# A change to a kernel

A Trainium2 kernel in Tile. Each change is traced through the code before it is run; then its result is given, and at the end why.

## The inputs

From the reference program:

~~~python
D_MODEL = 1024
BATCH = 1
SEQ = 512
DEPTH = 2
N_RET_HEADS = 4
RET_HEAD_DIM = 128
RET_WIDTH = N_RET_HEADS * RET_HEAD_DIM
POOL_WINDOWS = (2, 4, 8, 16)
POOL_GROUP_DIM = 128
POOL_WIDTH = len(POOL_WINDOWS) * POOL_GROUP_DIM
MIX_WIDTH = RET_WIDTH + POOL_WIDTH
IN_WIDTH = 4 * RET_WIDTH + POOL_WIDTH
CHUNK = 128
ROPE_BASE = 10000.0
CONV_WIDTH = 31
D_FF = -(-8 * D_MODEL // (3 * 256)) * 256
EPS = 1e-6
N_EVEN = (DEPTH + 1) // 2
N_ODD = DEPTH // 2
kernel_name = "retention_pool_conformer_hybrid"
_drawn_inputs = setup_inputs
def setup_inputs(seed: int = 0) -> dict:
    key = jax.random.key(seed)
    ks = jax.random.split(key, 24)
    f32 = jnp.float32
    def dense(k, shape, fan_in):
        return jax.random.normal(k, shape, f32) * (fan_in ** -0.5)
    def gain(k, shape):
        return 1.0 + 0.05 * jax.random.normal(k, shape, f32)
    def bias(k, shape):
        return 0.01 * jax.random.normal(k, shape, f32)
    return {
        "x": jax.random.normal(ks[0], (BATCH, SEQ, D_MODEL), f32),
        "positions": jnp.broadcast_to(jnp.arange(SEQ, dtype=jnp.int32), (BATCH, SEQ)),
        "mixer_norm_g": gain(ks[1], (DEPTH, D_MODEL)),
        "ffn_norm_g": gain(ks[2], (DEPTH, D_MODEL)),
        "final_norm_g": gain(ks[3], (D_MODEL,)),
        "ret_w_in": dense(ks[4], (N_EVEN, D_MODEL, IN_WIDTH), D_MODEL),
        "ret_norm_g": gain(ks[5], (N_EVEN, RET_WIDTH)),
        "pool_w": dense(ks[6], (N_EVEN, len(POOL_WINDOWS), POOL_GROUP_DIM, POOL_GROUP_DIM), POOL_GROUP_DIM),
        "pool_scale": gain(ks[7], (N_EVEN, POOL_WIDTH)),
        "mix_w_out": dense(ks[8], (N_EVEN, MIX_WIDTH, D_MODEL), MIX_WIDTH),
        "conv_w_pw1": dense(ks[9], (N_ODD, D_MODEL, 2 * D_MODEL), D_MODEL),
        "conv_b_pw1": bias(ks[10], (N_ODD, 2 * D_MODEL)),
        "conv_w_dw": dense(ks[11], (N_ODD, CONV_WIDTH, D_MODEL), CONV_WIDTH),
        "conv_b_dw": bias(ks[12], (N_ODD, D_MODEL)),
        "conv_ln_g": gain(ks[13], (N_ODD, D_MODEL)),
        "conv_ln_b": bias(ks[14], (N_ODD, D_MODEL)),
        "conv_w_pw2": dense(ks[15], (N_ODD, D_MODEL, D_MODEL), D_MODEL),
        "conv_b_pw2": bias(ks[16], (N_ODD, D_MODEL)),
        "ffn_w_gate": dense(ks[17], (DEPTH, D_MODEL, D_FF), D_MODEL),
        "ffn_w_up": dense(ks[18], (DEPTH, D_MODEL, D_FF), D_MODEL),
        "ffn_w_down": dense(ks[19], (DEPTH, D_FF, D_MODEL), D_FF),
    }
def setup_inputs(seed=0):
    import zlib
    import numpy as np
    out = dict(_drawn_inputs(seed))
    spreads = {}
    factors = {'ret_norm_g': 2.747,
     'conv_b_pw1': 8.0,
     'conv_b_dw': 6.593,
     'conv_ln_b': 22.095,
     'conv_b_pw2': 8.0,
     'pool_scale': 2.719,
     'conv_ln_g': 3.551}
    for name, (base, spread) in spreads.items():
        noise = np.random.default_rng([zlib.crc32(name.encode()), seed]).standard_normal(out[name].shape)
        drawn = base * np.exp(spread * noise) if base else spread * noise
        out[name] = __import__('jax').numpy.asarray(drawn.astype(out[name].dtype))
    for name, factor in factors.items():
        out[name] = (out[name] * factor).astype(out[name].dtype)
    return out
~~~

## The kernel

This version passes the check below. Parts that the changes do not touch are left out, as marked.

~~~python
from contextlib import ExitStack
import numpy as np
import concourse.bass as bass
import concourse.tile as tile
from concourse import mybir
from concourse._compat import with_exitstack
F32 = mybir.dt.float32
F32R = mybir.dt.float32r
I32 = mybir.dt.int32
AF = mybir.ActivationFunctionType
ALU = mybir.AluOpType
PSUM = bass.MemoryType.PSUM
P = 128
D = 1024
S = 512
KT = D // P
NT = S // P
H = 4
DFF = 2816
FT = DFF // P
FH = FT // 2
CW = 31
EPS = 1e-6
CHUNK = 2048
AHEAD = 1
WARM = 10
FULL = slice(0, S)
NDVE = 2
HALVES = (slice(0, S // 2), slice(S // 2, S))
_VEC = {}
# ... lines 31 to 35 left out
NVEC = _at
_CON = {}
# ... lines 38 to 41 left out
NCON = _at
TWO_PI = 6.283185307179586476925286766559
S1 = 2048.0
MAGIC = 12582912.0
# ... lines 46 to 51 left out
    for _ in range(n):
# ... lines 53 to 65 left out
def trunk(ctx: ExitStack, tc: tile.TileContext, a: dict):
    nc = tc.nc
    const = ctx.enter_context(tc.tile_pool(name="const", bufs=1))
    res = ctx.enter_context(tc.tile_pool(name="res", bufs=1))
    wp = ctx.enter_context(tc.tile_pool(name="wp", bufs=AHEAD + 1))
    xp = ctx.enter_context(tc.tile_pool(name="xp", bufs=1))
    wk = ctx.enter_context(tc.tile_pool(name="wk", bufs=2))
    sm = ctx.enter_context(tc.tile_pool(name="sm", bufs=2))
    pmm = ctx.enter_context(tc.tile_pool(name="pmm", bufs=3, space=PSUM))
    paux = ctx.enter_context(tc.tile_pool(name="paux", bufs=2, space=PSUM))
    vec = const.tile([P, NVEC], F32, name="vec")
    con = const.tile([P, NCON], F32, name="con")
    vg = const.tile([P, KT], F32, name="vg")
    def V(name, i=0, n=1):
        o, _ = _VEC[name]
        return vec[:, o + i:o + i + n]
    def C(name, i=0, n=None):
        o, w = _CON[name]
        return con[:, o + i:o + i + (w if n is None else n)]
    warm = sm.tile([P, 1], F32, tag="warm", name="warm", bufs=1)
# ... lines 86 to 89 left out
    ones = C("ones")
    zero = wk.tile([P, S], mybir.dt.bfloat16, tag="act", name="zero")
    nc.vector.memset(zero, 0.0)
    idle = paux.tile([P, S], F32, tag="aux", name="ps_idle")
    for _ in range(WARM):
# ... lines 95 to 103 left out
        for half in range(2):
# ... lines 105 to 109 left out
    def start_load():
        i = state["started"]
        if i >= len(plan):
            return
        state["started"] += 1
        name, j, kt, c = plan[i]
        raw = wp.tile([P, CHUNK], F32, tag="wr", name=f"wr{i}", bufs=AHEAD + 1)
        if i == 0:
            for k in range(KT):
                s = slice(k * c, (k + 1) * c)
                nc.sync.dma_start(X[:, k, :], xT[k])
                nc.sync.dma_start(raw[:, s], a[name][j][:, s])
            nc.sync.dma_start(con, a["con"])
        else:
            pieces = 4 if i == 1 else 1
            step = kt * c // pieces
            for k in range(pieces):
                s = slice(k * step, (k + 1) * step)
                nc.sync.dma_start(raw[:, s], a[name][j][:, s])
        raws[i] = raw
    def split_load(pieces=1):
        i = state["next"]
        if i >= len(plan):
            return
        if i not in raws:
            start_load()
        state["next"] += 1
        name, j, kt, c = plan[i]
        n = kt * c
        raw = raws.pop(i)
        wh = wp.tile([P, CHUNK], F32R, tag="wh", name=f"wh{i}")
        wl = wp.tile([P, CHUNK], F32R, tag="wl", name=f"wl{i}")
        ready[(name, j)] = (wh[:, :n].rearrange("p (k c) -> p k c", c=c),
                            wl[:, :n].rearrange("p (k c) -> p k c", c=c))
        pieces = KT if i == 0 else 4 if i == 1 else pieces
        step = n // pieces
        for k in range(pieces):
            s = slice(k * step, (k + 1) * step)
            nc.scalar.copy(wh[:, s], raw[:, s])
            nc.vector.tensor_tensor(wl[:, s], raw[:, s], wh[:, s].bitcast(F32), ALU.subtract)
            if i == 0:
                norm_input(k, vg[:, k:k + 1], None, xin)
            yield
    def chunk(name, j, ahead=AHEAD):
        i = state["used"]
        assert plan[i][:2] == (name, j), (plan[i], name, j)
        state["used"] += 1
        while state["next"] <= min(i + ahead, len(plan) - 1):
            for _ in split_load():
                pass
        return ready.pop((name, j))
    def mm3(out, wh, wl, xh, xl, start, stop):
        nc.tensor.matmul(out, lhsT=wh, rhs=xh, start=start, stop=False)
        nc.tensor.matmul(out, lhsT=wh, rhs=xl, start=False, stop=False)
        nc.tensor.matmul(out, lhsT=wl, rhs=xh, start=False, stop=stop)
    def feature_major(ps, wh, wl, xh, xl, cols=FULL, between={}):
        for k in range(KT):
            if k in between:
                between[k]()
            for i in range(2):
                c = slice(i * P, (i + 1) * P)
                mm3(ps[:, i, cols], wh[:, k, c], wl[:, k, c], xh[k][:, cols], xl[k][:, cols], k == 0, k == KT - 1)
    def split_scaled(h, l, src, scale):
        nc.scalar.activation(h, src, AF.Identity, scale=scale)
        nc.vector.scalar_tensor_tensor(l, src, scale, h.bitcast(F32), ALU.mult, ALU.subtract)
    def split(h, l, src):
        nc.scalar.copy(h, src)
        nc.vector.tensor_tensor(l, src, h.bitcast(F32), ALU.subtract)
    X = res.tile([P, KT, S], F32, name="X")
    xT = a["xT"].rearrange("(k p) s -> k p s", p=P)
    xin = None
    xgh = [None] * KT
    xgl = [None] * KT
    def norm_input(k, gain, acc, pool=None):
        pool = pool or xp
        xgh[k] = pool.tile([P, S], F32R, tag=f"xgh{k}", name=f"xgh{k}")
        xgl[k] = pool.tile([P, S], F32R, tag=f"xgl{k}", name=f"xgl{k}")
        split_scaled(xgh[k], xgl[k], X[:, k, :], gain)
        if acc is not None:
            square(k, acc)
    def square(k, acc):
        if k == 0:
            nc.scalar.activation(acc, X[:, 0, :], AF.Square)
        else:
            sq = wk.tile([P, S], F32, tag="sq", name=f"sq{k}")
            nc.scalar.activation(sq, X[:, k, :], AF.Square)
            nc.vector.tensor_tensor(acc, acc, sq, ALU.add)
    def rsqrt(v, n, tag):
        y = sm.tile([P, n], F32, tag=f"rs_y{tag}", name="rs_y")
        t = sm.tile([P, n], F32, tag=f"rs_t{tag}", name="rs_t")
        hv = sm.tile([P, n], F32, tag=f"rs_h{tag}", name="rs_h")
        half = sm.tile([P, n], I32, tag=f"rs_i{tag}", name="rs_i")
        nc.vector.tensor_single_scalar(half, v.bitcast(I32), 1, ALU.logical_shift_right)
        nc.vector.tensor_scalar(y.bitcast(I32), half, -1.0, float(0x5F3759DF), ALU.mult, ALU.add)
        nc.vector.tensor_scalar_mul(hv, v, -0.5)
        for _ in range(3):
            nc.vector.tensor_tensor(t, y, y, ALU.mult)
            nc.vector.tensor_tensor(t, t, hv, ALU.mult)
            nc.vector.scalar_tensor_tensor(y, t, 1.5, y, ALU.add, ALU.mult)
        return y
    def token_sums(acc, cols=FULL):
        ps = paux.tile([P, S], F32, tag="aux", name="ps_ms")
        n = (cols.stop - cols.start) // P
        for t in range(n):
            at = cols.start + t * P
            nc.tensor.matmul(ps[:, t:t + 1], lhsT=acc[:, at:at + P], rhs=ones, start=True, stop=True)
        return ps[:, :n]
    def spread(v, name, out=None):
        n = v.shape[1]
        ps = paux.tile([P, S], F32, tag="aux", name=f"ps_{name}")
        for t in range(n):
            nc.tensor.matmul(ps[:, t * P:(t + 1) * P], lhsT=v[:, t:t + 1].to_broadcast([P, P]),
                             rhs=ident, start=True, stop=True)
        if out is None:
            out = wk.tile([P, n * P], F32, tag=f"bc_{name}", name=f"bc_{name}", bufs=1)
        nc.scalar.copy(out, ps[:, :n * P])
        return out
    def inv_rms(acc, cols=FULL, out=None):
        ps = token_sums(acc, cols)
        n = ps.shape[1]
        v = sm.tile([P, n], F32, tag=f"ms{n}", name="ms")
        nc.vector.tensor_scalar(v, ps, 1.0 / D, EPS, ALU.mult, ALU.add)
        r = rsqrt(v, n, f"a{n}")
        return r, spread(r, "rms", out)
    def new_acc():
        return wk.tile([P, S], F32, tag="acc", name="acc", bufs=1)
    def pair(name):
        return pmm.tile([P, 2, S], F32, tag="mm", name=name)
    def add_residual(j, ps, gain=None, acc=None, bias=None):
        xx = X[:, 2 * j:2 * j + 2, :]
        if bias is None:
            nc.vector.tensor_tensor(xx, ps, xx, ALU.add)
        else:
            for i in range(2):
                nc.vector.scalar_tensor_tensor(X[:, 2 * j + i, :], ps[:, i, :], bias(2 * j + i),
                                               X[:, 2 * j + i, :], ALU.add, ALU.add)
        if acc is not None:
            for i in range(2):
# ... lines 248 to 250 left out
                else:
                    square(k, acc)
    def both(ap):
        return ap.unsqueeze(1).to_broadcast([P, 2, S])
    def mixer():
        nonlocal xin
        with ExitStack() as m:
            mx = m.enter_context(tc.tile_pool(name="mx", bufs=1, reuse_waits="tile"))
            xin = mx
            acc = new_acc()
            wh0, wl0 = chunk("w_qk", 0)
            HP, HS = P // 2, S // 2
            posi = mx.tile([P, HS], I32, tag="u", name="posi")
            for i in range(2):
                nc.sync.dma_start(posi[i * HP:(i + 1) * HP], a["pos"][i * HS:(i + 1) * HS].partition_broadcast(HP))
            nc.sync.dma_start(vec, a["vec"])
            qk = [xp.tile([P, S], F32, tag=f"xgh{i}", name=f"qk{i}") for i in range(8)]
            pss = [pair("ps_qk0")]
            feature_major(pss[0], wh0, wl0, xgh, xgl)
            for k in range(KT):
                square(k, acc)
            rtok, rb = inv_rms(acc)
            ang = mx.tile([P, HS], F32, tag="win", name="ang", bufs=2)
            kq = mx.tile([P, HS], F32, tag="win", name="kq", bufs=2)
            cosr = mx.tile([P, S], F32, name="cosr")
            sinr = mx.tile([P, S], F32, name="sinr")
            nc.vector.tensor_copy(ang, posi)
            nc.vector.tensor_scalar_mul(ang, ang, C("invf"))
            for scale, bits, n in ((S1, 5, 10), (1.0, 12, 4)):
                nc.vector.tensor_scalar(kq, ang, 1.0 / (TWO_PI * scale), MAGIC, ALU.mult, ALU.add)
                nc.vector.tensor_scalar_sub(kq, kq, MAGIC)
                for c in _parts(bits, n):
                    nc.vector.scalar_tensor_tensor(ang, kq, -c * scale, ang, ALU.mult, ALU.add)
            nc.vector.tensor_scalar(ang, ang, 3.1415925, -3.1415925, ALU.min, ALU.max)
            nc.scalar.activation(kq, ang, AF.Abs)
            nc.vector.tensor_scalar(kq, kq, -1.0, TWO_PI / 4, ALU.mult, ALU.add)
            for src in range(2):
                ps_, ts_ = slice(src * HP, (src + 1) * HP), slice(src * HS, (src + 1) * HS)
                for dst in range(2):
                    pd = slice(dst * HP, (dst + 1) * HP)
                    nc.scalar.activation(cosr[pd, ts_], kq[ps_], AF.Sin)
                    nc.scalar.activation(sinr[pd, ts_], ang[ps_], AF.Sin, scale=1.0 - 2.0 * dst)
            nc.vector.tensor_tensor(cosr, cosr, rb, ALU.mult)
            nc.vector.tensor_tensor(sinr, sinr, rb, ALU.mult)
            for j in range(4):
                if j:
                    pss.append(pair(f"ps_qk{j}"))
                    feature_major(pss[j], *chunk("w_qk", j), xgh, xgl)
                for i in range(2):
                    q = qk[2 * j + i]
                    b = wk.tile([P, S], F32, tag="act", name="rot")
                    nc.vector.tensor_tensor(q, pss[j][:, i, :], cosr, ALU.mult)
                    nc.vector.tensor_tensor(b[:HP], pss[j][HP:, i, :], sinr[HP:], ALU.mult)
                    nc.vector.tensor_tensor(b[HP:], pss[j][:HP, i, :], sinr[:HP], ALU.mult)
                    nc.vector.tensor_tensor(q, q, b, ALU.add)
            dec = mx.tile([P, H, S], F32, name="dec")
            nc.sync.dma_start(dec, a["dec"].rearrange("h p s -> p h s"))
            pw = wk.tile([P, 4, P], F32, tag="gu", name="pw")
            pwh = mx.tile([P, 4, P], F32R, name="pwh")
            pwl = mx.tile([P, 4, P], F32R, name="pwl")
            nc.sync.dma_start(pw, a["pool_w"].rearrange("g c d -> c g d"))
            split(pwh, pwl, pw)
            mh = [None] * KT
            ml = [None] * KT
            for g in range(4):
                mh[4 + g] = mx.tile([P, S], F32R, name=f"mh{4 + g}")
                ml[4 + g] = mx.tile([P, S], F32R, name=f"ml{4 + g}")
            def pool_group(gi, ps):
                w = (2, 4, 8, 16)[gi]
                u = mx.tile([P, 16 + S], F32, tag="u", name="u")
# ... lines 321 to 323 left out
                while d < w:
                    nxt = mx.tile([P, 16 + S], F32, tag="win", name="win", bufs=2)
# ... lines 326 to 328 left out
                y = wk.tile([P, S], F32, tag="act", name="y")
# ... lines 330 to 332 left out
                yh = mx.tile([P, S], F32R, tag="yh", name="yh")
                yl = mx.tile([P, S], F32R, tag="yl", name="yl")
                split(yh, yl, y)
                po = paux.tile([P, S], F32, tag="aux", name=f"ps_p{gi}")
# ... lines 337 to 361 left out
            v = [xp.tile([P, S], F32, tag=f"xgl{t}", name=f"v{t}") for t in range(NT)]
            token_major("v", lambda t, ps: nc.vector.tensor_scalar_mul(v[t], ps, rtok[:, t:t + 1]))
            pos_ = [pair(f"ps_o{i}") for i in range(2)]
            for h in range(H):
                sT = []
                for j in range(NT):
                    n = S - j * P
                    ps = paux.tile([P, S], F32, tag="aux", name=f"ps_s{h}{j}")
                    nc.tensor.matmul(ps[:, :n], lhsT=qk[4 + h][:, j * P:(j + 1) * P], rhs=qk[h][:, j * P:],
                                     start=True, stop=True)
                    s = mx.tile([P, n], F32, tag=f"sT{j}", name=f"sT{h}{j}", bufs=2)
# ... lines 373 to 379 left out
            ret = [xp.tile([P, S], F32, tag=f"xgl{t}", name=f"ret{t}") for t in range(NT)]
            st = sm.tile([P, NT * H, 6], F32, name="st", bufs=1)
            ag = sm.tile([P, NT * H, 2], F32, name="ag", bufs=1)
# ... lines 383 to 391 left out
            var = sm.tile([P, NT * H], F32, name="var", bufs=1)
# ... lines 393 to 398 left out
            def gate(t, ps):
                sg = xp.tile([P, S], F32, tag=f"xgl{4 + t}", name=f"sg{t}")
                nc.scalar.activation(sg, ps, AF.Silu, scale=rtok[:, t:t + 1])
                nc.vector.tensor_tensor(ret[t], ret[t], sg, ALU.mult)
            token_major("g", gate)
            acc = new_acc()
            for j2 in range(2):
                ws = [chunk("w_o", 2 * j2 + jj) for jj in range(2)]
                pss = [pair(f"ps_wo{2 * j2 + jj}") for jj in range(2)]
                for ks in ((4, 5, 6, 7), (0, 1, 2, 3)):
                    for jj in range(2):
                        wh, wl = ws[jj]
                        for k in ks:
                            if mh[k] is None:
                                pt = paux.tile([P, S], F32, tag="aux", name=f"ps_t{k}")
                                for t in range(NT):
                                    nc.tensor.transpose(pt[:, t * P:(t + 1) * P], ret[t][:, k * P:(k + 1) * P], ident)
                                mh[k] = mx.tile([P, S], F32R, tag=f"xgh{k}", name=f"mh{k}")
                                ml[k] = mx.tile([P, S], F32R, tag=f"xgl{k}", name=f"ml{k}")
                                split_scaled(mh[k], ml[k], pt, V("ret_g", k))
                            for i in range(2):
                                mm3(pss[jj][:, i, :], wh[:, k, i * P:(i + 1) * P], wl[:, k, i * P:(i + 1) * P],
                                    mh[k], ml[k], k == 4, k == 3)
                for jj in range(2):
                    add_residual(2 * j2 + jj, pss[jj], lambda k: V("ffn_g", k), acc)
            return acc
    def ffn(layer, acc, gain):
        with tc.tile_pool(name=f"hp{layer}", bufs=FH + 2, reuse_waits="tile") as hp:
            return ffn_in(layer, acc, gain, hp)
    def ffn_in(layer, acc, gain, hp):
        nacc = rb = None
        for half in range(2):
            hh, hl = [], []
            for f in range(FH):
                wh, wl = chunk(f"w_gu{layer}", half * FH + f)
                ps = pair(f"ps_gu{f}")
                feature_major(ps, wh, wl, xgh, xgl)
                if rb is None:
                    _, rb = inv_rms(acc)
                t = wk.tile([P, 2, S], F32, tag="gu", name="gu")
                s = wk.tile([P, S], F32, tag="act", name="act")
                nc.vector.tensor_tensor(t, ps, both(rb), ALU.mult)
                nc.scalar.activation(s, t[:, 0, :], AF.Silu)
                nc.vector.tensor_tensor(s, s, t[:, 1, :], ALU.mult)
                hh.append(hp.tile([P, S], F32R, tag="hh", name=f"hh{f}"))
                hl.append(hp.tile([P, S], F32R, tag="hl", name=f"hl{f}"))
                split(hh[f], hl[f], s)
            if half:
                nacc = new_acc()
            for j in range(3 if gain is None and half else 4):
                ps = pair(f"ps_dn{j}")
                for i in range(2):
                    down(ps, i, *chunk(f"w_dn{layer}", half * 8 + 2 * j + i), hh, hl)
                add_residual(j, ps, gain, nacc)
        if gain is None:
            finish(hh, hl, nacc)
        return nacc
    def down(ps, i, wh, wl, hh, hl, cols=FULL, between={}):
        for f in range(FH):
            if f in between:
                between[f]()
            mm3(ps[:, i, cols], wh[:, f, :], wl[:, f, :], hh[f][:, cols], hl[f][:, cols], f == 0, f == FH - 1)
    def finish(hh, hl, acc):
        A, B = HALVES
        for k in range(6):
            nc.scalar.activation(X[:, k, :], X[:, k, :], AF.Identity, scale=V("fin_g", k))
        ps = pair("ps_dn3")
        pts, stats = {}, {}
        def tail_add(i, cols):
            x = X[:, 6 + i, cols]
            nc.vector.tensor_tensor(x, ps[:, i, cols], x, ALU.add)
            sq = wk.tile([P, S // 2], F32, tag="sq", name="sqf")
            nc.scalar.activation(sq, x, AF.Square)
            nc.vector.tensor_scalar_mul(x, x, V("fin_g", 6 + i))
            return sq
        def turn(t, ks):
            if t not in pts:
                pts[t] = pair(f"ps_x{t}")
            for k in ks:
                nc.tensor.transpose(pts[t][:, k // 4, k % 4 * P:(k % 4 + 1) * P], X[:, k, t * P:(t + 1) * P], ident)
        def sums(cols, sqs):
            ps_ = stats[cols.start] = paux.tile([P, S], F32, tag="aux", name="ps_fs")
            for t in range(2):
                for n, src in enumerate([acc[:, cols]] + sqs):
                    nc.tensor.matmul(ps_[:, t:t + 1], lhsT=src[:, t * P:(t + 1) * P], rhs=ones,
                                     start=n == 0, stop=n == len(sqs))
        def scale_rows(cols):
            v = sm.tile([P, 2], F32, tag="ms2", name="ms")
            nc.vector.tensor_scalar(v, stats[cols.start][:, :2], 1.0 / D, EPS, ALU.mult, ALU.add)
            r = rsqrt(v, 2, "a2")
            for t in range(2):
                at = cols.start // P + t
                o = [wk.tile([P, S], F32, tag=g, name="o") for g in ("gu", "act")]
                nc.scalar.mul(o[0], pts[at][:, 0, :], r[:, t:t + 1])
                nc.vector.tensor_scalar_mul(o[1], pts[at][:, 1, :], r[:, t:t + 1])
                for i, q in enumerate((nc.scalar, nc.sync)):
                    q.dma_start(a["out"][at * P:(at + 1) * P, i * S:(i + 1) * S], o[i])
        w6 = chunk("w_dn1", 14)
        w7 = chunk("w_dn1", 15)
# ... lines 498 to 501 left out
        def at3():
            sums(A, [s6, s7])
            turn(0, range(8))
        def at6():
            turn(1, range(8))
# ... lines 507 to 515 left out
    def conv(acc):
        with ExitStack() as m:
            cx = m.enter_context(tc.tile_pool(name="cx", bufs=1, reuse_waits="tile"))
            cw = m.enter_context(tc.tile_pool(name="cw", bufs=2, reuse_waits="tile"))
            W = CW + S
            HS = S // 2
            rb = None
            d = cx.tile([P, KT, S], F32, name="d")
            zl = cx.tile([P, KT, S], F32R, name="zl")
            zh = cx.tile([P, KT, S], F32R, name="zh")
            dsum = new_acc()
            mus = cx.tile([P, S], F32, name="mus")
            lrs = cx.tile([P, S], F32, name="lrs")
            us, Rs, dgs = {}, {}, {}
            def gated(j, ps, cols):
                n = cols.stop - cols.start
                if j not in us:
                    us[j] = cw.tile([P, W], F32, tag="uv" if j < NDVE else "u", name=f"u{j}")
                    nc.vector.memset(us[j][:, :CW], 0.0)
                t = wk.tile([P, 2, n], F32, tag="gu", name="gu")
                s = wk.tile([P, n], F32, tag="act", name="act")
                nc.vector.tensor_tensor(t, ps[:, :, cols], rb[:, cols].unsqueeze(1).to_broadcast([P, 2, n]), ALU.mult)
                nc.scalar.activation(s, t[:, 1, :], AF.Sigmoid, bias=V("b_pw1", 8 + j))
                nc.vector.scalar_tensor_tensor(us[j][:, CW + cols.start:CW + cols.stop], t[:, 0, :], V("b_pw1", j), s,
                                               ALU.add, ALU.mult)
                if j < NDVE:
                    return
                if j not in Rs:
                    Rs[j] = cw.tile([P, 4, 28 + S], F32, tag="R", name=f"R{j}")
                    dgs[j] = cw.tile([P, 4, 8, 32], F32, tag="dg", name=f"dg{j}")
                    nc.gpsimd.tensor_tensor(
                        dgs[j].rearrange("p i g c -> p (i g) c"),
                        V("dw", 32 * j, 32).unsqueeze(2).to_broadcast([P, 32, 32]),
                        C("mask32").unsqueeze(1).to_broadcast([P, 32, 32]), ALU.mult)
                lo, hi = cols.start + 28 if cols.start else 0, cols.stop + 28
                for q in range(4):
                    nc.sync.dma_start(Rs[j][32 * q:32 * q + 32, :, lo:hi],
                                      us[j][:, q + lo:q + hi])
            def conv_tile(j, cols, between={}):
                if j < NDVE:
                    o = d[:, j, cols]
                    for q in range(CW):
                        at = slice(1 + q + cols.start, 1 + q + cols.stop)
                        if q == 0:
                            nc.vector.tensor_scalar(o, us[j][:, at], V("dwc", CW * j), V("b_dw", j), ALU.mult, ALU.add)
                        else:
                            nc.vector.scalar_tensor_tensor(o, us[j][:, at], V("dwc", CW * j + q), o, ALU.mult, ALU.add)
                else:
                    ps = paux.tile([P, S], F32, tag="aux", name=f"ps_c{j}")
                    n = cols.stop - cols.start
                    for g in range(8):
                        if g in between:
                            between[g]()
                        for i in range(4):
                            nc.tensor.matmul(ps[32 * i:32 * i + 32, :n], lhsT=dgs[j][:, i, g, :],
                                             rhs=Rs[j][:, i, 4 * g + cols.start:4 * g + cols.stop],
                                             start=g == 0, stop=g == 7, skip_group_check=True)
                    return ps[:, :n]
            def product(j, ps, w, cols, between={}):
                nonlocal rb
                feature_major(ps, *w, xgh, xgl, cols, between)
                if rb is None:
                    _, rb = inv_rms(acc)
            NP = KT - 3
            s1 = dsum
            s2 = cx.tile([P, S], F32, name="s2")
            piv = mus
            def bias_tile(j, ps):
                nc.scalar.activation(d[:, j, :], ps, AF.Identity, bias=V("b_dw", j))
            def first_sums(j):
                if j == 0:
                    nc.vector.tensor_copy(dsum, d[:, 0, :])
                else:
                    nc.vector.tensor_tensor(dsum, dsum, d[:, j, :], ALU.add)
            def second_sums(j, cols):
                sq = s2 if j == 0 else wk.tile([P, cols.stop - cols.start], F32, tag="sq", name="sqc")
                nc.scalar.activation(sq, d[:, j, cols], AF.Square)
                if j:
                    nc.vector.tensor_tensor(s2[:, cols], s2[:, cols], sq, ALU.add)
            def pivot_tile(j, ps, cols):
                dj = d[:, j, cols]
                nc.vector.scalar_tensor_tensor(dj, ps, V("b_dw", j), piv[:, cols], ALU.add, ALU.subtract)
                nc.vector.tensor_tensor(s1[:, cols], s1[:, cols], dj, ALU.add)
                second_sums(j, cols)
            def two(ap):
                return ap.unsqueeze(1).to_broadcast([P, 2, HS])
            def stats(cols):
                p1, p2 = token_sums(s1, cols), token_sums(s2, cols)
                mean = sm.tile([P, 2], F32, tag="lm", name="mean", bufs=1)
                var = sm.tile([P, 2], F32, tag="lv", name="var", bufs=1)
                t = sm.tile([P, 2], F32, tag="lt", name="msq", bufs=1)
                nc.vector.tensor_scalar_mul(mean, p1, 1.0 / D)
                nc.vector.tensor_scalar(var, p2, 1.0 / D, EPS, ALU.mult, ALU.add)
                nc.vector.tensor_tensor(t, mean, mean, ALU.mult)
                nc.vector.tensor_tensor(var, var, t, ALU.subtract)
                return mean, rsqrt(var, 2, "a2")
            def centre(cols):
                for j in range(0, KT, 2):
                    dj = d[:, j:j + 2, cols]
                    nc.vector.tensor_tensor(dj, dj, two(mus[:, cols]), ALU.subtract)
            def swish(cols, between={}):
                for j in range(0, KT, 2):
                    if j in between:
                        between[j]()
                    dj = d[:, j:j + 2, cols]
                    nc.vector.tensor_tensor(dj, dj, two(lrs[:, cols]), ALU.mult)
                    for i in (j, j + 1):
                        nc.scalar.activation(d[:, i, cols], d[:, i, cols], AF.Silu, scale=V("ln_g", i), bias=V("ln_b", i))
                    if j:
                        split_z(j - 2, cols)
                split_z(KT - 2, cols)
            def split_z(j, cols):
                dj = d[:, j:j + 2, cols]
                nc.vector.tensor_copy(zh[:, j:j + 2, cols], dj)
                nc.vector.tensor_tensor(zl[:, j:j + 2, cols], dj, zh[:, j:j + 2, cols].bitcast(F32), ALU.subtract)
            for j in range(KT - 2):
                ps = pair(f"ps_pw{j}")
                product(j, ps, chunk("w_pw1", j), FULL)
                gated(j, ps, FULL)
                if j > NDVE:
                    bias_tile(j - 1, conv_tile(j - 1, FULL))
            for j in range(NDVE):
                conv_tile(j, FULL)
            for j in range(NP):
                first_sums(j)
            A, B = HALVES
            zhs = [zh[:, k, :] for k in range(KT)]
            zls = [zl[:, k, :] for k in range(KT)]
            row = {}
            def pivot():
                v = sm.tile([P, NT], F32, tag="lp", name="piv", bufs=1)
                nc.vector.tensor_scalar_mul(v, token_sums(dsum), 1.0 / (NP * P))
                row["piv"] = v
            def note(name, f, *args):
                row[name] = f(*args)
            with tc.manual_schedule(engines={mybir.EngineType.PE, mybir.EngineType.DVE, mybir.EngineType.Activation,
                                             mybir.EngineType.SP}):
                p6, p7 = [pair(f"ps_pw{j}") for j in (6, 7)]
                w6 = chunk("w_pw1", 6)
                start_load()
                product(6, p6, w6, A, {4: pivot, 7: lambda: spread(row["piv"], "mu", piv)})
                gated(6, p6, A)
                nc.vector.scalar_tensor_tensor(s1, piv, -float(NP), dsum, ALU.mult, ALU.add)
                for j in range(NP):
                    nc.vector.tensor_tensor(d[:, j, :], d[:, j, :], piv, ALU.subtract)
                    second_sums(j, FULL)
                c5 = conv_tile(5, FULL)
                w7 = chunk("w_pw1", 7, 0)
                product(7, p7, w7, A)
                start_load()
                pivot_tile(5, c5, FULL)
                gated(7, p7, A)
                product(6, p6, w6, B)
                c6 = conv_tile(6, A)
                gated(6, p6, B)
                for _ in split_load():
                    pass
                pivot_tile(6, c6, A)
                product(7, p7, w7, B)
                gated(7, p7, B)
                warm = sm.tile([P, 1], F32, tag="warm", name="warm2", bufs=1)
                nc.scalar.activation(warm, ones, AF.Silu)
                load = split_load(2)
                next(load)
                pivot_tile(7, conv_tile(7, A), A)
                c6 = conv_tile(6, B, {4: lambda: note("A", stats, A)})
                pivot_tile(6, c6, B)
                c7 = conv_tile(7, B, {0: lambda: spread(row["A"][0], "mu", mus[:, A]),
                                      2: lambda: spread(row["A"][1], "lrs", lrs[:, A])})
                centre(A)
                swish(A, {4: lambda: pivot_tile(7, c7, B)})
                w0 = chunk("w_pw2", 0, 0)
                w1 = chunk("w_pw2", 1, 0)
                q0, q1 = [pair(f"ps_p2{j}") for j in range(2)]
                feature_major(q0, *w0, zhs, zls, A, {4: lambda: note("B", stats, B),
                                                     7: lambda: spread(row["B"][0], "mu", mus[:, B])})
                next(load)
                centre(B)
                feature_major(q1, *w1, zhs, zls, A, {3: lambda: spread(row["B"][1], "lrs", lrs[:, B])})
                swish(B)
                feature_major(q0, *w0, zhs, zls, B)
                feature_major(q1, *w1, zhs, zls, B)
            nacc = new_acc()
            for j in range(4):
                ps = (q0, q1)[j] if j < 2 else pair(f"ps_p2{j}")
                if j >= 2:
                    feature_major(ps, *chunk("w_pw2", j), zhs, zls)
                add_residual(j, ps, lambda k: V("ffn_g", 8 + k), nacc, bias=lambda k: V("b_pw2", k))
            return nacc
    acc = mixer()
    acc = ffn(0, acc, lambda k: V("mix_g", 8 + k))
    acc = conv(acc)
    acc = ffn(1, acc, None)
def _chunks(w, cols, kt=None):
    K, M = w.shape
    kt = K // P if kt is None else kt
    n = K // (kt * P)
    a = w.reshape(n, kt, P, M // cols, cols).transpose(0, 3, 2, 1, 4)
    return np.ascontiguousarray(a).reshape(n * (M // cols), P, kt * cols)
def _paired(a, b):
    K, M = a.shape
    return np.stack([a.reshape(K, M // P, P), b.reshape(K, M // P, P)], 2).reshape(K, 2 * M)
def _cols(v):
    return np.asarray(v).reshape(-1, P).T
def _constants():
# ... lines 721 to 726 left out
    half = P // 2
    inv = f(10000.0) ** (-np.arange(half, dtype=f) / f(half))
    con[:, _CON["invf"][0]] = np.tile(inv.astype(f), 2)
# ... lines 730 to 737 left out
def kernel(**inputs):
# ... lines 739 to 767 left out
    for name, v in ins.items():
        v = np.ascontiguousarray(v)
        arrays[f"in_{name}"] = v
        args[name] = nc.dram_tensor(f"in_{name}", v.shape, mybir.dt.from_np(v.dtype), kind="ExternalInput").ap()
    args["out"] = nc.dram_tensor("out_0", (S, D), F32, kind="ExternalOutput").ap()
# ... lines 773 to 777 left out
~~~

## The check

Each version is built for the chip and then run in the instruction-level simulator with its race detector on. The run must end, and the outputs must be finite and agree with the reference within bounds. A version can fail by a data race, a semaphore race, a deadlock, NaN or inf, wrong values, a read of memory that it has not written, or a refusal by the build. The simulator fills memory that was never written with NaN and refuses most reads of bytes that still belong to an earlier tile. Tile gives a tile its slot at its first write; tiles of one tag take their slots in the order in which the code first writes them, while other ready work may be reordered; a deadlock over slots is found when the kernel is built.

## Change 1, to the kernel above

~~~diff
--- before.py
+++ after.py
@@ -162,8 +162,8 @@
         nc.tensor.matmul(out, lhsT=wh, rhs=xh, start=start, stop=False)
         nc.tensor.matmul(out, lhsT=wh, rhs=xl, start=False, stop=False)
         nc.tensor.matmul(out, lhsT=wl, rhs=xh, start=False, stop=stop)
-    def feature_major(ps, wh, wl, xh, xl, cols=FULL, between={}):
-        for k in range(KT):
+    def feature_major(ps, wh, wl, xh, xl, cols=FULL, between={}, ks=range(KT)):
+        for k in ks:
             if k in between:
                 between[k]()
             for i in range(2):
@@ -224,13 +224,10 @@
             out = wk.tile([P, n * P], F32, tag=f"bc_{name}", name=f"bc_{name}", bufs=1)
         nc.scalar.copy(out, ps[:, :n * P])
         return out
-    def inv_rms(acc, cols=FULL, out=None):
-        ps = token_sums(acc, cols)
-        n = ps.shape[1]
-        v = sm.tile([P, n], F32, tag=f"ms{n}", name="ms")
-        nc.vector.tensor_scalar(v, ps, 1.0 / D, EPS, ALU.mult, ALU.add)
-        r = rsqrt(v, n, f"a{n}")
-        return r, spread(r, "rms", out)
+    def inv_rms(acc):
+        v = sm.tile([P, NT], F32, tag="ms", name="ms")
+        nc.vector.tensor_scalar(v, token_sums(acc), 1.0 / D, EPS, ALU.mult, ALU.add)
+        return rsqrt(v, NT, "a4")
     def new_acc():
         return wk.tile([P, S], F32, tag="acc", name="acc", bufs=1)
     def pair(name):
@@ -269,7 +266,12 @@
             feature_major(pss[0], wh0, wl0, xgh, xgl)
             for k in range(KT):
                 square(k, acc)
-            rtok, rb = inv_rms(acc)
+            rtok = inv_rms(acc)
+            pss.append(pair("ps_qk1"))
+            row = {}
+            feature_major(pss[1], *chunk("w_qk", 1), xgh, xgl,
+                          between={5: lambda: row.update(rb=spread(rtok, "rms"))})
+            rb = row["rb"]
             ang = mx.tile([P, HS], F32, tag="win", name="ang", bufs=2)
             kq = mx.tile([P, HS], F32, tag="win", name="kq", bufs=2)
             cosr = mx.tile([P, S], F32, name="cosr")
@@ -289,19 +291,20 @@
                 for dst in range(2):
                     pd = slice(dst * HP, (dst + 1) * HP)
                     nc.scalar.activation(cosr[pd, ts_], kq[ps_], AF.Sin)
-                    nc.scalar.activation(sinr[pd, ts_], ang[ps_], AF.Sin, scale=1.0 - 2.0 * dst)
+                    nc.scalar.activation(sinr[pd, ts_], ang[ps_], AF.Sin, scale=2.0 * dst - 1.0)
             nc.vector.tensor_tensor(cosr, cosr, rb, ALU.mult)
             nc.vector.tensor_tensor(sinr, sinr, rb, ALU.mult)
             for j in range(4):
-                if j:
+                if j > 1:
                     pss.append(pair(f"ps_qk{j}"))
                     feature_major(pss[j], *chunk("w_qk", j), xgh, xgl)
                 for i in range(2):
                     q = qk[2 * j + i]
                     b = wk.tile([P, S], F32, tag="act", name="rot")
+                    nc.scalar.copy(b[:HP], pss[j][HP:, i, :])
+                    nc.scalar.copy(b[HP:], pss[j][:HP, i, :])
                     nc.vector.tensor_tensor(q, pss[j][:, i, :], cosr, ALU.mult)
-                    nc.vector.tensor_tensor(b[:HP], pss[j][HP:, i, :], sinr[HP:], ALU.mult)
-                    nc.vector.tensor_tensor(b[HP:], pss[j][:HP, i, :], sinr[:HP], ALU.mult)
+                    nc.vector.tensor_tensor(b, b, sinr, ALU.mult)
                     nc.vector.tensor_tensor(q, q, b, ALU.add)
             dec = mx.tile([P, H, S], F32, name="dec")
             nc.sync.dma_start(dec, a["dec"].rearrange("h p s -> p h s"))
@@ -426,23 +429,30 @@
         with tc.tile_pool(name=f"hp{layer}", bufs=FH + 2, reuse_waits="tile") as hp:
             return ffn_in(layer, acc, gain, hp)
     def ffn_in(layer, acc, gain, hp):
-        nacc = rb = None
+        nacc = None
+        row = {}
         for half in range(2):
             hh, hl = [], []
+            def hidden(ps):
+                t = wk.tile([P, 2, S], F32, tag="gu", name="gu")
+                s = wk.tile([P, S], F32, tag="act", name="act")
+                nc.vector.tensor_tensor(t, ps, both(row["rb"]), ALU.mult)
+                nc.scalar.activation(s, t[:, 0, :], AF.Silu)
+                nc.vector.tensor_tensor(s, s, t[:, 1, :], ALU.mult)
+                hh.append(hp.tile([P, S], F32R, tag="hh", name=f"hh{len(hh)}"))
+                hl.append(hp.tile([P, S], F32R, tag="hl", name=f"hl{len(hl)}"))
+                split(hh[-1], hl[-1], s)
+            pss = []
             for f in range(FH):
                 wh, wl = chunk(f"w_gu{layer}", half * FH + f)
-                ps = pair(f"ps_gu{f}")
-                feature_major(ps, wh, wl, xgh, xgl)
-                if rb is None:
-                    _, rb = inv_rms(acc)
-                t = wk.tile([P, 2, S], F32, tag="gu", name="gu")
-                s = wk.tile([P, S], F32, tag="act", name="act")
-                nc.vector.tensor_tensor(t, ps, both(rb), ALU.mult)
-                nc.scalar.activation(s, t[:, 0, :], AF.Silu)
-                nc.vector.tensor_tensor(s, s, t[:, 1, :], ALU.mult)
-                hh.append(hp.tile([P, S], F32R, tag="hh", name=f"hh{f}"))
-                hl.append(hp.tile([P, S], F32R, tag="hl", name=f"hl{f}"))
-                split(hh[f], hl[f], s)
+                pss.append(pair(f"ps_gu{f}"))
+                late = {}
+                if not half and f == 1:
+                    r = inv_rms(acc)
+                    late = {5: lambda: row.update(rb=spread(r, "rms"))}
+                feature_major(pss[-1], wh, wl, xgh, xgl, between=late)
+                while pss and row:
+                    hidden(pss.pop(0))
             if half:
                 nacc = new_acc()
             for j in range(3 if gain is None and half else 4):
@@ -519,7 +529,6 @@
             cw = m.enter_context(tc.tile_pool(name="cw", bufs=2, reuse_waits="tile"))
             W = CW + S
             HS = S // 2
-            rb = None
             d = cx.tile([P, KT, S], F32, name="d")
             zl = cx.tile([P, KT, S], F32R, name="zl")
             zh = cx.tile([P, KT, S], F32R, name="zh")
@@ -527,7 +536,7 @@
             mus = cx.tile([P, S], F32, name="mus")
             lrs = cx.tile([P, S], F32, name="lrs")
             us, Rs, dgs = {}, {}, {}
-            def gated(j, ps, cols):
+            def gated(j, ps, cols, between=lambda: None):
                 n = cols.stop - cols.start
                 if j not in us:
                     us[j] = cw.tile([P, W], F32, tag="uv" if j < NDVE else "u", name=f"u{j}")
@@ -536,6 +545,7 @@
                 s = wk.tile([P, n], F32, tag="act", name="act")
                 nc.vector.tensor_tensor(t, ps[:, :, cols], rb[:, cols].unsqueeze(1).to_broadcast([P, 2, n]), ALU.mult)
                 nc.scalar.activation(s, t[:, 1, :], AF.Sigmoid, bias=V("b_pw1", 8 + j))
+                between()
                 nc.vector.scalar_tensor_tensor(us[j][:, CW + cols.start:CW + cols.stop], t[:, 0, :], V("b_pw1", j), s,
                                                ALU.add, ALU.mult)
                 if j < NDVE:
@@ -571,26 +581,16 @@
                                              rhs=Rs[j][:, i, 4 * g + cols.start:4 * g + cols.stop],
                                              start=g == 0, stop=g == 7, skip_group_check=True)
                     return ps[:, :n]
-            def product(j, ps, w, cols, between={}):
-                nonlocal rb
-                feature_major(ps, *w, xgh, xgl, cols, between)
-                if rb is None:
-                    _, rb = inv_rms(acc)
-            NP = KT - 3
+            PV = (NDVE, NDVE + 1)
             s1 = dsum
             s2 = cx.tile([P, S], F32, name="s2")
             piv = mus
             def bias_tile(j, ps):
                 nc.scalar.activation(d[:, j, :], ps, AF.Identity, bias=V("b_dw", j))
-            def first_sums(j):
-                if j == 0:
-                    nc.vector.tensor_copy(dsum, d[:, 0, :])
-                else:
-                    nc.vector.tensor_tensor(dsum, dsum, d[:, j, :], ALU.add)
             def second_sums(j, cols):
-                sq = s2 if j == 0 else wk.tile([P, cols.stop - cols.start], F32, tag="sq", name="sqc")
+                sq = s2 if j == PV[0] else wk.tile([P, cols.stop - cols.start], F32, tag="sq", name="sqc")
                 nc.scalar.activation(sq, d[:, j, cols], AF.Square)
-                if j:
+                if j != PV[0]:
                     nc.vector.tensor_tensor(s2[:, cols], s2[:, cols], sq, ALU.add)
             def pivot_tile(j, ps, cols):
                 dj = d[:, j, cols]
@@ -609,43 +609,61 @@
                 nc.vector.tensor_tensor(t, mean, mean, ALU.mult)
                 nc.vector.tensor_tensor(var, var, t, ALU.subtract)
                 return mean, rsqrt(var, 2, "a2")
-            def centre(cols):
-                for j in range(0, KT, 2):
-                    dj = d[:, j:j + 2, cols]
-                    nc.vector.tensor_tensor(dj, dj, two(mus[:, cols]), ALU.subtract)
-            def swish(cols, between={}):
-                for j in range(0, KT, 2):
-                    if j in between:
-                        between[j]()
-                    dj = d[:, j:j + 2, cols]
-                    nc.vector.tensor_tensor(dj, dj, two(lrs[:, cols]), ALU.mult)
-                    for i in (j, j + 1):
-                        nc.scalar.activation(d[:, i, cols], d[:, i, cols], AF.Silu, scale=V("ln_g", i), bias=V("ln_b", i))
-                    if j:
-                        split_z(j - 2, cols)
-                split_z(KT - 2, cols)
+            def centre(j, cols):
+                dj = d[:, j:j + 2, cols]
+                nc.vector.tensor_tensor(dj, dj, two(mus[:, cols]), ALU.subtract)
+            def swish(j, cols):
+                dj = d[:, j:j + 2, cols]
+                nc.vector.tensor_tensor(dj, dj, two(lrs[:, cols]), ALU.mult)
+                for i in (j, j + 1):
+                    nc.scalar.activation(d[:, i, cols], d[:, i, cols], AF.Silu, scale=V("ln_g", i), bias=V("ln_b", i))
             def split_z(j, cols):
                 dj = d[:, j:j + 2, cols]
                 nc.vector.tensor_copy(zh[:, j:j + 2, cols], dj)
                 nc.vector.tensor_tensor(zl[:, j:j + 2, cols], dj, zh[:, j:j + 2, cols].bitcast(F32), ALU.subtract)
+            row = {}
+            def pivot():
+                nc.vector.tensor_tensor(dsum, d[:, PV[0], :], d[:, PV[1], :], ALU.add)
+                v = sm.tile([P, NT], F32, tag="lp", name="piv", bufs=1)
+                nc.vector.tensor_scalar_mul(v, token_sums(dsum), 1.0 / (2 * P))
+                row["piv"] = v
+            def into_sums(j):
+                dj = d[:, j, :]
+                nc.vector.tensor_tensor(dj, dj, piv, ALU.subtract)
+                if j not in PV:
+                    nc.vector.tensor_tensor(s1, s1, dj, ALU.add)
+                second_sums(j, FULL)
+            pss = []
             for j in range(KT - 2):
-                ps = pair(f"ps_pw{j}")
-                product(j, ps, chunk("w_pw1", j), FULL)
-                gated(j, ps, FULL)
+                late = {}
+                if j == 1:
+                    r = inv_rms(acc)
+                    late = {5: lambda: row.update(rb=spread(r, "rms"))}
+                if j == PV[1] + 2:
+                    late = {6: pivot}
+                pss.append(pair(f"ps_pw{j}"))
+                feature_major(pss[j], *chunk("w_pw1", j), xgh, xgl, between=late)
+                if j:
+                    rb = row["rb"]
+                    for i in (0, 1) if j == 1 else (j,):
+                        gated(i, pss[i], FULL)
+                if j == PV[1] + 2:
+                    spread(row["piv"], "mu", piv)
+                    nc.vector.scalar_tensor_tensor(s1, piv, -2.0, dsum, ALU.mult, ALU.add)
+                    for i in PV:
+                        into_sums(i)
                 if j > NDVE:
-                    bias_tile(j - 1, conv_tile(j - 1, FULL))
+                    ps = conv_tile(j - 1, FULL)
+                    if j - 1 in PV:
+                        bias_tile(j - 1, ps)
+                    else:
+                        pivot_tile(j - 1, ps, FULL)
             for j in range(NDVE):
                 conv_tile(j, FULL)
-            for j in range(NP):
-                first_sums(j)
+                into_sums(j)
             A, B = HALVES
             zhs = [zh[:, k, :] for k in range(KT)]
             zls = [zl[:, k, :] for k in range(KT)]
-            row = {}
-            def pivot():
-                v = sm.tile([P, NT], F32, tag="lp", name="piv", bufs=1)
-                nc.vector.tensor_scalar_mul(v, token_sums(dsum), 1.0 / (NP * P))
-                row["piv"] = v
             def note(name, f, *args):
                 row[name] = f(*args)
             with tc.manual_schedule(engines={mybir.EngineType.PE, mybir.EngineType.DVE, mybir.EngineType.Activation,
@@ -653,46 +671,57 @@
                 p6, p7 = [pair(f"ps_pw{j}") for j in (6, 7)]
                 w6 = chunk("w_pw1", 6)
                 start_load()
-                product(6, p6, w6, A, {4: pivot, 7: lambda: spread(row["piv"], "mu", piv)})
+                feature_major(p6, *w6, xgh, xgl, A)
                 gated(6, p6, A)
-                nc.vector.scalar_tensor_tensor(s1, piv, -float(NP), dsum, ALU.mult, ALU.add)
-                for j in range(NP):
-                    nc.vector.tensor_tensor(d[:, j, :], d[:, j, :], piv, ALU.subtract)
-                    second_sums(j, FULL)
                 c5 = conv_tile(5, FULL)
                 w7 = chunk("w_pw1", 7, 0)
-                product(7, p7, w7, A)
+                feature_major(p7, *w7, xgh, xgl, A)
                 start_load()
                 pivot_tile(5, c5, FULL)
                 gated(7, p7, A)
-                product(6, p6, w6, B)
+                feature_major(p6, *w6, xgh, xgl, B)
                 c6 = conv_tile(6, A)
                 gated(6, p6, B)
                 for _ in split_load():
                     pass
                 pivot_tile(6, c6, A)
-                product(7, p7, w7, B)
-                gated(7, p7, B)
-                warm = sm.tile([P, 1], F32, tag="warm", name="warm2", bufs=1)
-                nc.scalar.activation(warm, ones, AF.Silu)
+                pivot_tile(7, conv_tile(7, A), A)
+                feature_major(p7, *w7, xgh, xgl, B, {4: lambda: note("A", stats, A),
+                                                     7: lambda: spread(row["A"][0], "mu", mus[:, A])})
+                centre(0, A)
+                gated(7, p7, B, lambda: centre(2, A))
+                c6 = conv_tile(6, B, {2: lambda: spread(row["A"][1], "lrs", lrs[:, A])})
                 load = split_load(2)
+                swish(0, A)
+                centre(4, A)
+                swish(2, A)
+                split_z(0, A)
+                centre(6, A)
+                swish(4, A)
+                split_z(2, A)
+                pivot_tile(6, c6, B)
+                swish(6, A)
+                split_z(4, A)
+                w0 = chunk("w_pw2", 0, 0)
+                q0, q1 = [pair(f"ps_p2{j}") for j in range(2)]
+                feature_major(q0, *w0, zhs, zls, A, ks=range(2))
+                pivot_tile(7, conv_tile(7, B), B)
+                split_z(6, A)
                 next(load)
-                pivot_tile(7, conv_tile(7, A), A)
-                c6 = conv_tile(6, B, {4: lambda: note("A", stats, A)})
-                pivot_tile(6, c6, B)
-                c7 = conv_tile(7, B, {0: lambda: spread(row["A"][0], "mu", mus[:, A]),
-                                      2: lambda: spread(row["A"][1], "lrs", lrs[:, A])})
-                centre(A)
-                swish(A, {4: lambda: pivot_tile(7, c7, B)})
-                w0 = chunk("w_pw2", 0, 0)
+                feature_major(q0, *w0, zhs, zls, A, {5: lambda: note("B", stats, B)}, ks=range(2, KT))
+                next(load)
                 w1 = chunk("w_pw2", 1, 0)
-                q0, q1 = [pair(f"ps_p2{j}") for j in range(2)]
-                feature_major(q0, *w0, zhs, zls, A, {4: lambda: note("B", stats, B),
-                                                     7: lambda: spread(row["B"][0], "mu", mus[:, B])})
-                next(load)
-                centre(B)
-                feature_major(q1, *w1, zhs, zls, A, {3: lambda: spread(row["B"][1], "lrs", lrs[:, B])})
-                swish(B)
+                feature_major(q1, *w1, zhs, zls, A, {0: lambda: spread(row["B"][0], "mu", mus[:, B]),
+                                                     5: lambda: spread(row["B"][1], "lrs", lrs[:, B])})
+                centre(0, B)
+                centre(2, B)
+                for j in range(0, KT, 2):
+                    swish(j, B)
+                    if j < 4:
+                        centre(j + 4, B)
+                    if j:
+                        split_z(j - 2, B)
+                split_z(6, B)
                 feature_major(q0, *w0, zhs, zls, B)
                 feature_major(q1, *w1, zhs, zls, B)
             nacc = new_acc()
~~~

### Trace

1. The hunks, in order.
   - `feature_major` gains `ks=range(KT)`, which selects the k range.
   - `inv_rms(acc)` returns only the rsqrt tile. Its tag `ms` [128,4] replaces `ms4`, and the spread moves to the callers.
   - The mixer computes `ps_qk1` (pmm slot 2) before the angles, and writes `rb` (tag `bc_rms`, bufs=1) inside it at k=5.
   - The sign of `sinr` is flipped. The rotation now copies swapped halves by ScalarE into `b` (tag `act`), then does one full-height multiply.
   - `ffn_in` delays the consumption of `ps_gu0` until `rb` exists, through `hidden` and the list `pss`.
   - In `conv`, `product`, `first_sums` and `NP` go. The pivot comes from tiles 2 and 3, `into_sums` is added, and `centre`/`swish` work per pair.
   - In the manual block the conv tiles, stats, spreads, centring and q0 are reordered, q0 is split over `ks`, and `warm2` is removed.

2. `ks`. The flags remain `k == 0, k == KT - 1`. Calls with `ks=range(2)` and `ks=range(2, KT)` give start at k=0, none for 1..6, and stop at k=7. What touches q0's banks between the two calls? `conv_tile(7, B)` and `stats` write paux tiles, and two live tiles never share a bank. By the Trainium skill's page on PSUM a start clears bits only in its own bank and quadrants, so q0's partial sum survives. The later B-column call restarts the bank's bits after the A group has ended; the data stay.

3. `inv_rms` shapes. `token_sums(acc)` with FULL gives n=4 and `ps[:, :4]`, matching `[P, NT]` and `rsqrt(v, NT, "a4")`. No printed caller passes the removed arguments. `finish` builds its own `ms2` tile. The left-out lines of `finish` and `token_major` are not guessed at. SBUF growth is nil.

4. Mixer start. Is `rb` set before use? `between={5: ...}` runs inside the call, so `row["rb"]` exists afterwards. `rtok` is emitted earlier. Weights: chunk 0 split chunks 0 and 1; chunk 1 splits chunk 2 into the `wh` slot of chunk 0, whose last readers (`ps_qk0`) are emitted already. PSUM: qk0 and qk1 take two of three pairs, qk2 the third, and qk3 takes qk0's after its rotation. The loop's `if j > 1` avoids recomputing j=1, and `pss[j]` indexes match. `qk` lives in `xp` under `xgh{i}`, whereas the first `xgh` tiles come from `xin`, set to `mx` before `chunk("w_qk", 0)`; no collision arises.

5. Rotation sign. Old: `b[:64] = ps[64:] * sinr[64:]`, where rows 64.. had dst=1, scale -1, giving -sin. New: `b[:64] = ps[64:]`, then times `sinr[:64]` with scale 2*0-1 = -1, again -sin. For rows 64..127: old +sin from `sinr[:64]`, new scale +1. The values are equal, and `rb` is identical on all partitions because `spread` broadcasts.
   Operands: `tensor_tensor(b, b, sinr)` has two SBUF inputs both starting at partition 0, so the quadrant rule holds. ScalarE may read PSUM, and `b` is fully written by the two copies. ScalarE and VectorE both read one bank of `pss[j]`; could they collide? Tile serialises same-bank pairs of two engines within a tensor. Closed.

6. ffn. Half 0, f=0: `pss=[ps_gu0]`, `row` is empty, so nothing is consumed. f=1: `inv_rms` is emitted, product 1 runs with the spread at k=5, then `hidden(ps_gu0)` and `hidden(ps_gu1)` run. f=2..10: one each. Half 1: `row` is non-empty, so each is consumed at once. `hh` lengths: 11 per half, and `hh[-1]`, `hl[-1]` are the new ones. Two of three pairs are held at most before consumption. `hidden` is redefined per half and sees that half's lists. `bc_rms` of the mixer has its last read before the ffn spread in program order.

7. conv loop, `rb`. j=0: product only. j=1: `inv_rms(acc)`, product with spread, `rb = row["rb"]`, then `gated(0)`, `gated(1)`. `gated` closes over `rb`, a local of `conv`; it is bound before the first call. Tiles `u0`, `u1` use tag `uv`, bufs=2. j=2: `u2`, `R2`. j=3: `u3`, `R3`, `conv_tile(2)`, bias into `d[2]`. j=4: `R4` takes R2's slot, whose reader is emitted; then `conv_tile(3)` fills `d[3]`.

8. Pivot at j=5. `late = {6: pivot}` writes `dsum = d2 + d3`; both were emitted at j=3 and j=4. `dsum` shares tag `acc` (bufs=1) with the argument `acc`, whose last read is the `token_sums` at j=1, so the first write at j=5 finds it released. The scale 1/(2*128) matches 256 channels. After the product, `spread(..., piv)` writes all of `mus`, then `s1 = -2*piv + dsum`. `into_sums(2)` writes all of `s2`, since `j == PV[0]`, and `into_sums(3)` adds. Then `pivot_tile(4)` reads `piv`, `s1` and `s2`, all written.

9. Is each of eight tiles counted once? Tiles 2 and 3 through `dsum`, with `j not in PV` blocking a second add; 4 by `pivot_tile`; 0 and 1 by `into_sums` after `conv_tile`; 5, 6, 7 by `pivot_tile` per half or full. Squares: 2,3,4,0,1,5,6,7. The sums are complete, and the variance is of pivot-centred values, so `stats` stays well conditioned. A pivot from 256 channels instead of 640 changes rounding slightly.

10. Manual block, weights. `chunk("w_pw1", 6)` splits 7; `start_load` brings pw2_0 and then pw2_1 into the two `wr` slots. `for _ in split_load()` for pw2_0 needs w6's `wh` slot; `feature_major(p6, *w6, ..., B)` stands before it. `split_load(2)` for pw2_1 does nothing until the first `next(load)`, which stands after `feature_major(p7, *w7, ..., B)`, the last reader of w7. `w1 = chunk("w_pw2", 1, 0)` follows both `next` calls, so both pieces are written and `ready` holds the key.

11. Manual block, paux (two slots), in program order: c5, released by `pivot_tile(5)`; c6A by `pivot_tile(6, A)`; c7A by its pivot; p1 and p2 of stats A by the mean and var ops; mu-A by the ScalarE copy; c6B from g=0, with lrs-A at g=2 in the other slot; c7B after `pivot_tile(6, c6, B)`; stats B at k=5, after c7B's release; mu-B, lrs-B. Every new tile's slot is freed by an instruction issued earlier, so no cycle forms. Pairs: p6, p7, q0 fit three; q1 needs p6's slot, whose last reader is `gated(6, p6, B)`, earlier.

12. `mus` serves as pivot and mean. Is half A overwritten too soon? The last pivot readers of A are `pivot_tile(5)`, `(6, A)` and `(7, A)`, all before the k=7 spread in product 7 B. Half B is read by `pivot_tile(7, ..., B)` and overwritten only during q1. Tags `lm`, `lv`, `lt` have bufs=1; mean A's reader, the mu-A spread, precedes stats B.

13. Order per pair, half A: centre 0, centre 2 (within `gated(7)`), the lrs spread, swish 0, centre 4, swish 2, split 0, centre 6, swish 4, split 2, swish 6, split 4, then q0 for k=0,1, then split 6 before k=2..7. Centre 6 precedes swish 6, and its tiles 6A, 7A are pivoted already. Half B: centres 0,2; swish 0, centre 4; swish 2, centre 6, split 0; swish 4, split 2; swish 6, split 4; split 6. Each appears once and in order.

14. R reads. `conv_tile(7, A)` follows `gated(7, p7, A)`, whose transfers fill columns 0..283; the last read is 28+256=284 exclusive. `conv_tile(7, B)` follows `gated(7, p7, B)`. Removing `warm2` drops an output nobody reads; a needed activation table is loaded before each activation by the compiler.

15. Weighing. No fault was found. The riskiest new access is the early overwrite of `mus[:, A]` inside product 7 B while `mus` is still the pivot; `pivot_tile(7, conv_tile(7, A), A)` standing before that product closes it, with B columns disjoint. The sign flip agrees with the new row pairing. The remaining risk lies in the left-out lines and in the builder's handling of the manual order. The forecast is a pass.

Verdict before the run: it passes the check (chance of passing: 90 in 100).

### Result

The version passed the check.

## Why change 1 passed

A near version deadlocked:

~~~text
DeadlockException: Deadlock detected!
Tile wh62_4796 (needed by I-4798, InstTensorCopy from kernel.py::148) is waiting for a slot of tag 'wh' of pool 'wp' (bufs=2); all of that tag's slots are held by wh60_4535, wh61_4736.
Tile wr64_5147 (needed by I-5148, InstDMACopy from kernel.py::128) is waiting for a slot of tag 'wr' of pool 'wp' (bufs=2); all of that tag's slots are held by wr62_4794, wr63_5076.
If the tiles on a line above must be live at the same time, raise bufs= for their tag or give some of them another tag.
  line 802, in kernel: with tile.TileContext(nc) as tc:
~~~

From that version to this one:

~~~diff
--- before.py
+++ after.py
@@ -704,5 +704,4 @@
                 split_z(4, A)
                 w0 = chunk("w_pw2", 0, 0)
-                w1 = chunk("w_pw2", 1, 0)
                 q0, q1 = [pair(f"ps_p2{j}") for j in range(2)]
                 feature_major(q0, *w0, zhs, zls, A, ks=range(2))
@@ -712,4 +711,5 @@
                 feature_major(q0, *w0, zhs, zls, A, {5: lambda: note("B", stats, B)}, ks=range(2, KT))
                 next(load)
+                w1 = chunk("w_pw2", 1, 0)
                 feature_major(q1, *w1, zhs, zls, A, {0: lambda: spread(row["B"][0], "mu", mus[:, B]),
                                                      5: lambda: spread(row["B"][1], "lrs", lrs[:, B])})
~~~

The easiest place to break was the two-slot `wh` tag. `load = split_load(2)` is a generator: `state["next"]` does not move until the first `next(load)`. In this version both `next(load)` calls run first, filling w1's `wh` tile in the slot freed by `feature_major(p7, *w7, xgh, xgl, B, ...)`. Then `w1 = chunk("w_pw2", 1, 0)` finds `state["next"]` already past its index, splits nothing and pops `ready`.

The near version calls that `chunk` before any `next(load)`. Its `while` loop therefore splits w1 itself, and the later `next(load)` starts the following tile. That fits the message: `wh62_4796`, needed by a copy, waits while `wh60_4535` and `wh61_4736` (by this count w0 and w1) hold both slots. In manual order that ScalarE copy stands ahead of the B-half `swish`, which feeds the last reads of w0 and w1 in the two B products. So the slot can never free. `wr64_5147` waiting on `wr62_4794` and `wr63_5076` is likely a consequence: `wr62_4794` cannot be drained.

The deciding rule, that a third tile of a two-slot tag waits for a release, comes from the message; the lazy generator comes from the code.

On a chip. No chip run of this version is shown, and a pass in the simulator leaves that open.

The trace in hindsight. Step 10 decided it: `split_load(2)` "does nothing until the first `next(load)`", and `w1` "follows both `next` calls". That is the order the near version breaks, though step 15 ranked the overwrite of `mus[:, A]` as the greater risk.

Step 2 has a false placement: asked what runs between the two q0 calls, it answers "`conv_tile(7, B)` and `stats` write paux tiles". `stats` for B runs inside the second call, at k=5. The conclusion holds, since both write other tiles.

The pass settles, for the simulator, the slot order of steps 10 and 11 and the early overwrite of step 12. Step 3 set aside the left-out parts of `finish` and `token_major`; step 15 left them as remaining risk.

To carry over. When a weight load is a Python generator and a fetch such as `chunk` also advances the same counter, trace the counter at each `next` and each fetch. In a manual order, check that no extra tile of a two-slot tag is written before the last reads of at least one of the two it holds.
